# A change to a kernel

A Trainium2 kernel in Tile. Each change is traced through the code before it is run; then its result is given, and at the end why.

## The inputs

From the reference program:

~~~python
D_MODEL = 2048
BATCH = 1
SEQ = 256
DEPTH = 1
MLSTM_HEADS = 4
MLSTM_QK_DIM = 256
MLSTM_V_DIM = 512
MLSTM_QK_WIDTH = MLSTM_HEADS * MLSTM_QK_DIM
MLSTM_WIDTH = MLSTM_HEADS * MLSTM_V_DIM
CHUNK = 64
N_GATE_COLS = 4 * MLSTM_HEADS
LRU_WIDTH = D_MODEL
LRU_BLOCKS = 16
LRU_BLOCK_DIM = LRU_WIDTH // LRU_BLOCKS
LRU_C = 8.0
CONV_W = 4
CONV_LEFT = 2
N_DIR = 2
NORM_EPS = 1e-6
N_IN = 2 * MLSTM_QK_WIDTH + 3 * MLSTM_WIDTH + N_GATE_COLS + 2 * LRU_WIDTH + 2 * D_MODEL
kernel_name = "hybrid_mlstm_rglru_gated_parallel_encoder"
_drawn_inputs = setup_inputs
def setup_inputs(seed: int = 0) -> dict:
    key = jax.random.key(seed)
    ks = jax.random.split(key, 16)
    f32 = jnp.float32
    nrm = lambda k, shape, scale: jax.random.normal(k, shape, f32) * scale
    x = jax.random.normal(ks[0], (BATCH, SEQ, D_MODEL), f32)
    norm_g = 1.0 + nrm(ks[1], (DEPTH, D_MODEL), 0.02)
    w_in = nrm(ks[2], (DEPTH, D_MODEL, N_IN), D_MODEL ** -0.5)
    i_bias = nrm(ks[3], (DEPTH, 2 * MLSTM_HEADS), 0.1)
    f_bias = 3.0 + 3.0 * jax.random.uniform(ks[4], (DEPTH, 2 * MLSTM_HEADS), f32)
    b_if = jnp.concatenate([i_bias, f_bias], axis=-1)
    head_g = 1.0 + nrm(ks[5], (DEPTH, MLSTM_WIDTH), 0.02)
    conv_w = nrm(ks[6], (DEPTH, CONV_W, LRU_WIDTH), CONV_W ** -0.5)
    conv_b = nrm(ks[7], (DEPTH, LRU_WIDTH), 0.02)
    w_rg = nrm(ks[8], (DEPTH, N_DIR, 2, LRU_BLOCKS, LRU_BLOCK_DIM, LRU_BLOCK_DIM), LRU_BLOCK_DIM ** -0.5)
    b_rg = nrm(ks[9], (DEPTH, N_DIR, 2, LRU_WIDTH), 0.02)
    u = jax.random.uniform(ks[10], (DEPTH, N_DIR, LRU_WIDTH), f32, 0.9, 0.999)
    lru_lambda = jnp.log(u) - jnp.log1p(-u)
    w_branch_a = nrm(ks[11], (DEPTH, MLSTM_WIDTH, D_MODEL), MLSTM_WIDTH ** -0.5)
    w_branch_b = nrm(ks[12], (DEPTH, LRU_WIDTH, D_MODEL), LRU_WIDTH ** -0.5)
    w_out = nrm(ks[13], (DEPTH, D_MODEL, D_MODEL), D_MODEL ** -0.5)
    final_g = 1.0 + nrm(ks[14], (D_MODEL,), 0.02)
    return {"x": x, "norm_g": norm_g, "w_in": w_in, "b_if": b_if, "head_g": head_g,
            "conv_w": conv_w, "conv_b": conv_b, "w_rg": w_rg, "b_rg": b_rg,
            "lru_lambda": lru_lambda, "w_branch_a": w_branch_a, "w_branch_b": w_branch_b,
            "w_out": w_out, "final_g": final_g}
def setup_inputs(seed=0):
    import zlib
    import numpy as np
    out = dict(_drawn_inputs(seed))
    spreads = {}
    factors = {'norm_g': 4.261, 'head_g': 8.0, 'b_rg': 8.0, 'final_g': 2.783}
    for name, (base, spread) in spreads.items():
        noise = np.random.default_rng([zlib.crc32(name.encode()), seed]).standard_normal(out[name].shape)
        drawn = base * np.exp(spread * noise) if base else spread * noise
        out[name] = __import__('jax').numpy.asarray(drawn.astype(out[name].dtype))
    for name, factor in factors.items():
        out[name] = (out[name] * factor).astype(out[name].dtype)
    return out
~~~

## The kernel

This version passes the check below. Parts that the changes do not touch are left out, as marked.

~~~python
from contextlib import ExitStack
import numpy as np
import concourse.bass as bass
import concourse.tile as tile
from concourse import mybir
from concourse.masks import make_identity
from concourse._compat import with_exitstack
F32 = mybir.dt.float32
F32R = mybir.dt.float32r
AF = mybir.ActivationFunctionType
ALU = mybir.AluOpType
ACT = mybir.EngineType.Activation
P = 128
S = 256
D = 2048
KT = D // P
NB = 512
KC = 2
HP = 10000000
NH = 4
EPS = 1e-6
NEG = -1e30
S_WB, S_GB, S_GA, S_WA = [((0, 2, 4), (0, 2, 4))] * 4
S_OZ = (((4, 0), (2, 4)), ((4,), (1,)), ((4, 0), (2, 5)), ((4, 0), (0, 2)))
S_V = (((4,), (4,)), ((4,), (4,)))
S_WO = (0, 1, 2, 4)
L_WB, L_GB, L_GA, L_WA = ((0, 2, 4), (0, 2, 4)), ((0, 2, 4), (0, 2, 4)), ((0, 2, 4), (0, 2, 4)), ((0, 2, 4), (1, 3, 5))
L_WO = (0, 2, 4, 6)
LEAD = 3
H_FORMS = (4, 0)
LATE = {(st, p): (k[p], l[p]) for st, k, l in (("wb", S_WB, L_WB), ("gb", S_GB, L_GB), ("ga", S_GA, L_GA), ("wa", S_WA, L_WA))
        for p in range(2)}
LATE["wo", 0] = (S_WO, L_WO)
PLAN = (dict(Y=('c0', '', '', 'c1',),
             V=('', '', 'c2 c3', 'g0', '', '', 'g1', '', '', '', 'g2 g3',),
             O=('', '', 'e0 e1', '', '', '', 'r1', 'r0 s0',),
             X=('m0', 'm1 f0', 's1', '', 'h f1',)),
        dict(Y=('', 'c0', '', 'c1',),
             O=('', '', 'c2 g0', '', '', '', '', 'c3 g1 g2', '', 'g3', '', 'e0',),
             X=('m0', 'e1 r0 m1', '', 'r1', 's1 f0', 's0 f1', '', 'h',)))
FIRST = ('', '', 'y0', 'y1',)
PK_NORM, PK_HEAD, PK_CB, PK_CW, PK_BRG, PK_LAM = 0, 1, 2, 3, 7, 11
BLK_Q, BLK_K, BLK_V, BLK_O, BLK_Z, BLK_XB, BLK_ZB, BLK_GA, BLK_GB = 0, 2, 4, 8, 12, 16, 20, 24, 28
def f(ap):
    return ap.bitcast(F32)
@with_exitstack
def hybrid_encoder(ctx: ExitStack, tc: tile.TileContext, x, xt, pk, bif, fg, wg, wi, wr, wa, wb, wo, wq, out):
    nc = tc.nc
    pe, act, dve, pool, sp = nc.tensor, nc.scalar, nc.vector, nc.gpsimd, nc.sync
    cst = ctx.enter_context(tc.tile_pool(name="cst", bufs=1))
    slot = ctx.enter_context(tc.tile_pool(name="slot", bufs=1))
    wp = ctx.enter_context(tc.tile_pool(name="wp", bufs=1))
    hp = ctx.enter_context(tc.tile_pool(name="hp", bufs=1))
    pacc = ctx.enter_context(tc.tile_pool(name="pacc", bufs=2, space=bass.MemoryType.PSUM))
    paux = ctx.enter_context(tc.tile_pool(name="paux", bufs=1, space=bass.MemoryType.PSUM))
    uid = [0]
    def name(n):
        uid[0] += 1
        return f"{n}_{uid[0]}"
    def ct(shape, n, dt=F32):
        return cst.tile(shape, dt, tag=n, name=n)
    def sl(tag, dt=F32, cols=4096):
        return slot.tile([P, cols], dt, tag=tag, name=name("s" + tag))
    auxn = [0]
    def aux(i=None):
        if i is None:
            i = auxn[0] % 4
            auxn[0] += 1
        return paux.tile([P, NB], F32, tag=f"aux{i}", name=name("aux"))
    def acc_pair():
        t = pacc.tile([P, 2 * NB], F32, tag="acc", name=name("acc"))
        return [t[:, :NB], t[:, NB:]], t
    def urgent():
        uid[0] += 1
        return tc.high_priority(offset=HP - 30 * uid[0])
    class Cols:
        def __init__(self, tiles, width):
            self.tiles, self.width = tiles, width
        def __call__(self, a, b):
            i = a // self.width
            return self.tiles[i][:, a - i * self.width:b - i * self.width]
    queue, lanes = [], []
    last_dma, last_copy, last_sub = [None], [None], [None]
    def tick():
        if queue:
            c = queue.pop(0)
            if c is not None:
                c()
        for lane in lanes:
            for c in lane.pop(0) if lane else ():
                c()
    def drain_to(fn):
        while fn in queue:
            tick()
    def drain():
        while queue or any(lanes):
            tick()
        lanes.clear()
    first_dma = [None]
    rawn, extra = [0], [True]
    def raw_tile():
        i = rawn[0] % 7
        rawn[0] += 1
        if i < 2 and extra[0]:
            return wp.tile([P, KC * NB], F32, tag=f"sum{i}", name=name("raw"))
        return wp.tile([P, KC * NB], F32, tag="raw", name=name("raw"), bufs=5)
    sumn = [0]
    def sum_tile():
        i = sumn[0] % 3
        sumn[0] += 1
        if i < 2:
            return wp.tile([P, KC * NB], F32, tag=f"sum{i}", name=name("sum"))
        return hp.tile([P, 2 * NB], F32, tag="vhi", name=name("sum"))
    plan, at = [], [0]
    def stage(g):
        staged, kq, v, b11 = g
        with urgent():
            r1 = sum_tile()
            sp.dma_start(r1, v[:, :2 * NB])
            bh, bl = b11()
            act.copy(bh, r1[:, :NB])
            dve.tensor_sub(bl, r1[:, :NB], f(bh))
            pool.dma_start(r1, v[:, NB:3 * NB], accum_op=ALU.add)
        staged[kq] = r1, bh, bl
    def advance():
        at[0] += 1
        while plan and plan[0][0] - LEAD < at[0]:
            stage(plan.pop(0)[1])
    def load_chunk(src, dst=None, tag="w", bufs=4, parts=1, between=()):
        with urgent():
            raw = raw_tile()
            if dst is None:
                hi = wp.tile([P, KC * NB], F32R, tag=tag + "hi", name=name(tag + "hi"), bufs=bufs)
                lo = wp.tile([P, KC * NB], F32R, tag=tag + "lo", name=name(tag + "lo"), bufs=bufs)
            else:
                hi, lo = dst
            w = KC * NB // parts
            for i in range(parts):
                r = slice(i * w, (i + 1) * w)
                last_dma[0] = (act if between and i == 0 else sp).dma_start(raw[:, r], src[:, r]).ins
                if i == 0:
                    first_dma[0] = last_dma[0]
            for i in range(parts):
                r = slice(i * w, (i + 1) * w)
                if i < len(between):
                    between[i]()
                last_copy[0] = act.copy(hi[:, r], raw[:, r]).ins
                last_sub[0] = dve.tensor_sub(lo[:, r], raw[:, r], f(hi[:, r])).ins
        return hi, lo
    def block_nat(src, xhi, xlo):
        ps, _ = acc_pair()
        for kq in range(KT // KC):
            tick()
            advance()
            hi, lo = load_chunk(src[kq])
            for kk in range(KC):
                k = kq * KC + kk
                wh, wl = hi[:, kk * NB:(kk + 1) * NB], lo[:, kk * NB:(kk + 1) * NB]
                for tb in range(2):
                    o = k * S + tb * P
                    a, b = xhi(o, o + P), xlo(o, o + P)
                    pe.matmul(ps[tb], a, wh, start=(k == 0), stop=False)
                    pe.matmul(ps[tb], a, wl, start=False, stop=False)
                    pe.matmul(ps[tb], b, wh, start=False, stop=(k == KT - 1))
        return ps
    def four(v):
        return v.rearrange("p (a b) -> p a b", b=S)
    def pair(src, xhi, xlo, forms, kqs, dst, b11, epilogue, sums=None, places=None, calm=False, gsrc=None, staged={}):
        aps = []
        accs = [acc_pair()[1] for _ in range(2)]
        banks = [[v[:, :NB], v[:, NB:]] for v in accs]
        began = set()
        places = places or kqs
        rest = [kq for kq in range(KT // KC) if kq not in kqs]
        seq = [kqs[places.index(i)] if i in places else rest.pop(0) for i in range(KT // KC)]
        kl = seq[-1]
        def mm(ps, a, b, wh, wl, stop):
            pe.matmul(ps, a, wh, start=id(ps) not in began, stop=False)
            began.add(id(ps))
            pe.matmul(ps, a, wl, start=False, stop=False)
            pe.matmul(ps, b, wh, start=False, stop=stop)
        def split(hi, lo, v):
            act.copy(hi, v)
            dve.tensor_sub(lo, v, f(hi))
        def wpair():
            return [wp.tile([P, KC * NB], F32R, tag=t, name=name(t), bufs=4) for t in ("whi", "wlo")]
        def products(kq, last):
            lf, rt_ = slice(0, NB), slice(NB, 2 * NB)
            with urgent():
                if kq in staged:
                    t1, bh, bl = staged[kq]
                    r2 = raw_tile()
                    sp.dma_start(r2, gsrc[kq][:, 2 * NB:])
                    v2 = four(r2)
                    t1 = four(t1)
                    t2 = four(hp.tile([P, 2 * NB], F32, tag="vlo", name=name("t")))
                else:
                    r1, r2 = raw_tile(), raw_tile()
                    if gsrc:
                        sp.dma_start(r1, gsrc[kq][:, :2 * NB])
                        sp.dma_start(r2, gsrc[kq][:, 2 * NB:])
                    else:
                        sp.dma_start(r1, src[0][kq])
                        sp.dma_start(r2, src[1][kq])
                    bh, bl = b11()
                    split(bh, bl, r1[:, lf])
                    if sums:
                        t1, t2 = sums()
                    else:
                        t1, t2 = [four(hp.tile([P, 2 * NB], F32, tag=t, name=name("t"))) for t in ("vhi", "vlo")]
                    v1, v2 = four(r1), four(r2)
                    dve.tensor_add(t1[:, :2], v1[:, 2:], v1[:, :2])
                    dve.tensor_add(t1[:, 2:], v2[:, :2], v1[:, 2:])
                h1, l1 = wpair()
                split(four(h1), four(l1), t1)
                dve.tensor_add(t2[:, :2], t1[:, :2], v2[:, :2])
                dve.tensor_add(t2[:, 2:], v2[:, 2:], t2[:, :2])
                h2, l2 = wpair()
                split(four(h2), four(l2), t2)
                h3, l3 = wpair()
                split(h3, l3, r2)
            fm = forms[kq]
            def xb(kk, tb):
                o = (kq * KC + kk) * S + tb * P
                return xhi(o, o + P), xlo(o, o + P)
            def sf(i):
                return [v[:, i * P:(i + 1) * P] for v in fm]
            if not aps:
                aps.extend(aux(i) for i in range(4))
            p1, p5, p7, p6 = aps
            mm(p1, *xb(0, 0), bh, bl, last)
            mm(p5, *sf(0), h1[:, lf], l1[:, lf], last)
            mm(p7, *sf(2), h1[:, rt_], l1[:, rt_], last)
            mm(p6, *sf(1), h2[:, lf], l2[:, lf], last)
            mm(banks[0][1], *xb(1, 1), h2[:, rt_], l2[:, rt_], False)
            mm(banks[0][0], *xb(1, 0), h3[:, rt_], l3[:, rt_], False)
            mm(banks[1][0], *sf(3), h3[:, lf], l3[:, lf], False)
        def plain(kq, jj):
            hi, lo = load_chunk(src[jj][kq])
            for kk in range(KC):
                o = (kq * KC + kk) * S
                c = slice(kk * NB, (kk + 1) * NB)
                for tb in range(2):
                    mm(banks[jj][tb], xhi(o + tb * P, o + tb * P + P), xlo(o + tb * P, o + tb * P + P),
                       hi[:, c], lo[:, c], kq == kl and kk == KC - 1)
        last = max(places)
        for i, kq in enumerate(seq[:last + 1]):
            if gsrc:
                advance()
            if kq in kqs:
                products(kq, i == last)
            else:
                for jj in range(2):
                    if lanes or not aps:
                        tick()
                    plain(kq, jj)
        p1, p5, p7, p6 = aps
        if not dst:
            dst.extend(hp.tile([P, 2 * NB], F32, tag=t, name=name(t)) for t in ("to", "zz"))
        (d11, d21), (d12, d22) = [(v[:, :NB], v[:, NB:]) for v in dst]
        with urgent():
            act.copy(d11, p1)
            dve.tensor_add(d12, p6, d11)
            dve.tensor_add(d21, p7, d12)
            dve.tensor_sub(d12, p5, d12)
            dve.tensor_sub(d22, p5, d21)
        for jj in range(2):
            for kq in seq[last + 1:]:
                tick()
                plain(kq, jj)
            with urgent():
                dve.tensor_add(dst[jj], dst[jj], accs[jj])
                if not calm:
                    epilogue(jj)
            if calm:
                epilogue(jj)
    def halves(t, i):
        return t[:, i * 1024:i * 1024 + NB], t[:, i * 1024 + NB:(i + 1) * 1024]
    def make_form(fm, full=None, parts=None, temp=None):
        u = xp.rearrange("p a b -> p (a b)") if temp is None else temp
        if full is None:
            full = u[:, NB:2 * NB]
            hi, lo = parts
            v = full if len(hi.shape) == 2 else full.rearrange("p (k s) -> p k s", s=S)
            dve.tensor_add(v, f(hi), f(lo))
        a11, a21, a12, a22 = [full[:, i * P:(i + 1) * P] for i in range(4)]
        s1, s2, s3, s4 = [u[:, i * P:(i + 1) * P] for i in range(4)]
        dve.tensor_sub(s1, a21, a22)
        dve.tensor_sub(s2, s1, a11)
        dve.tensor_sub(s3, a11, a21)
        dve.tensor_add(s4, a12, s2)
        act.copy(fm[0], u[:, :NB])
        dve.tensor_sub(fm[1], u[:, :NB], f(fm[0]))
    def block_first(src, xhi, xlo, pre=()):
        ps, _ = acc_pair()
        for kq in range(KT // KC):
# ... lines 297 to 310 left out
        return ps
    def half_tr(src, half, after=None, turn=False):
        ps, both = acc_pair()
        for kq in range(4):
# ... lines 315 to 328 left out
    def fold(dst, both):
        t = hp.tile([P, NB], F32, tag="fold", name=name("fold"), bufs=1)
        t3 = t.rearrange("p (m s) -> p m s", m=2)
        with urgent():
            act.copy(t3, both[:, :, 1, :])
            d3 = dst if len(dst.shape) == 3 else dst.rearrange("p (m s) -> p m s", m=2)
            dve.tensor_add(d3, both[:, :, 0, :], t3)
        return dst
    def evac_split(dst_hi, dst_lo, ps):
        with urgent():
            act.copy(dst_hi, ps)
            dve.tensor_sub(dst_lo, ps, f(dst_hi))
# ... lines 341 to 346 left out
        for _ in range(11):
# ... lines 348 to 350 left out
    def hhi(a, b):
        return hl_t[:, a + a // S * S:a + a // S * S + b - a]
    def hlo(a, b):
        return hl_t[:, a + a // S * S + S:a + a // S * S + S + b - a]
# ... lines 355 to 357 left out
    def x_norm(k):
        with urgent():
            g = ng_[:, k:k + 1]
            v = xs[:, k * S:(k + 1) * S]
            act.mul(hhi(k * S, (k + 1) * S), v, g)
            dve.scalar_tensor_tensor(out=hlo(k * S, (k + 1) * S), in0=v, scalar=g,
                                     in1=f(hhi(k * S, (k + 1) * S)), op0=ALU.mult, op1=ALU.subtract)
    def x_piece(i):
        r = slice(i * 2 * S, (i + 1) * 2 * S)
        with urgent():
            sp.dma_start(xs[:, r], xt[:, r])
            x_norm(2 * i)
            x_norm(2 * i + 1)
# ... lines 371 to 375 left out
    def x_first():
        with urgent(), tc.issue_after(first_dma[0]):
            act.copy(wu, wu)
        x_norm(0)
    def x_second():
        with urgent():
            act.copy(xs[:1, 4 * S:4 * S + 1], wu[:1, :])
        x_norm(1)
# ... lines 384 to 386 left out
        pre.append(load_chunk(wi[BLK_Q][i], parts=3 - i))
# ... lines 388 to 391 left out
    def et(shape):
        n = int(np.prod(shape[1:]))
        o = eoff[0]
        eoff[0] += n
        v = est[:shape[0], o:o + n]
        if len(shape) == 3:
            v = v.rearrange("p (a b) -> p a b", b=shape[2])
        return v
    ident = ct([P, P], "ident")
# ... lines 401 to 424 left out
    rt = hp.tile([P, 2 * NB], F32R, tag="vhi", name="rt")
    st_ = hp.tile([P, 2 * NB], F32R, tag="vlo", name="st_")
# ... lines 427 to 436 left out
    NS = 48
# ... lines 438 to 442 left out
    RECT = {(0, 0): (0, P), (0, 1): (0, S), (1, 0): (0, S), (1, 1): (P, S)}
    gst = {}
    def wtv(dh, tb):
        if not wt_:
            wt_.append(sl("A"))
        return wt_[0][:, (dh * 2 + tb) * S:(dh * 2 + tb + 1) * S]
    diag = et([P, S])
    def r_load(i):
        tb, hf = i // 2, i % 2
        v = xn[:, i * 1024:(i + 1) * 1024]
        with tc.issue_after(last_dma[0]):
            sp.dma_start(v, x[tb * P:(tb + 1) * P, hf * 1024:(hf + 1) * 1024])
        act.activation(v, v, AF.Square, accum_out=ssq[:, tb, hf:hf + 1])
    def r_sum():
        for tb in range(2):
            dve.tensor_scalar(rstd[:, tb:tb + 1], ssq[:, tb, 0:1], ssq[:, tb, 1:2], 1.0 / D,
                              op0=ALU.add, op1=ALU.mult)
        dve.tensor_scalar_add(rstd, rstd, EPS)
        for tb in range(2):
            pool.tensor_tensor(rstd[:, tb:tb + 1], rstd[:, tb:tb + 1], mhalf, op=ALU.pow)
            dve.tensor_scalar_mul(diag[:, tb * P:(tb + 1) * P], ident, rstd[:, tb:tb + 1])
        dve.tensor_scalar_mul(rq, rstd, 1.0 / 16.0)
    def r_row():
        ps = aux()
        pe.matmul(ps[:, :S], ones, diag, start=True, stop=True)
        dve.tensor_copy(rbc, ps[:, :S])
    hn = []
    def x_scale(i):
        if i == 0:
            hn.append(sl("B"))
        for k in range(4 * i, 4 * i + 4):
            r = slice(k * S, (k + 1) * S)
            dve.scalar_tensor_tensor(out=hn[0][:, r], in0=xs[:, r], scalar=ng_[:, k:k + 1], in1=rbc,
                                     op0=ALU.mult, op1=ALU.mult)
    def h_renew(i):
        h4 = hl_t[:, i * 8 * S:(i + 1) * 8 * S].rearrange("p (k q s) -> p k q s", q=2, s=S)
        v = hn[0][:, i * 4 * S:(i + 1) * 4 * S].rearrange("p (k s) -> p k s", s=S)
        with urgent():
            act.copy(h4[:, :, 0, :], v)
            dve.tensor_sub(h4[:, :, 1, :], v, f(h4[:, :, 0, :]))
# ... lines 483 to 497 left out
        for tb in range(2):
# ... lines 499 to 532 left out
    def g_rows():
        aps = aux()
        for tb in range(2):
            pe.transpose(aps[:, tb * P:(tb + 1) * P], an[:, tb, :], ident)
        dve.tensor_copy(ar, aps[:, :S])
        dve.tensor_tensor_scan(mr[0:32, :], ar[0:32, :], ar[0:32, :], 0.0, op0=ALU.max, op1=ALU.max)
        dve.tensor_tensor_scan(mr[32:64, ::-1], ar[32:64, ::-1], ar[32:64, ::-1], 0.0, op0=ALU.max, op1=ALU.max)
        act.copy(arh, ar)
        dve.tensor_sub(arl, ar, f(arh))
    def g_max():
        mps = aux()
        for tb in range(2):
            pe.transpose(mps[:, tb * P:(tb + 1) * P], mr[:, tb * P:(tb + 1) * P], ident)
        mpv = mps[:, :2 * P].rearrange("p (t d r) -> p t d r", t=2, d=4)[:, :, 0:2, 0:4]
        dve.tensor_scalar_mul(negM.rearrange("p t (d c) -> p t d c", d=2), mpv, -1.0)
        dve.tensor_add(em, negM, gst["cum"])
        act.activation(em, em, AF.Exp)
# ... lines 550 to 572 left out
    def qk_block(blk, key, i, pre=()):
        ps = block_first(wi[blk], hhi, hlo, pre) if pre else None
        for m in range(2):
# ... lines 576 to 578 left out
            else:
                v = hp.tile([P, 2 * NB], F32, tag="to" if m == 0 else "zz", name=name("kt"))[:, :NB]
# ... lines 581 to 591 left out
    def s_mul(h):
        i, o = h // 2, (h % 2) * NB
        ps = aux()
        for tb in range(2):
# ... lines 596 to 604 left out
        den = hp.tile([P, 2, 2], F32, tag="den", name=name("den"), bufs=2)
# ... lines 606 to 612 left out
        rd = hp.tile([P, 2, 2], F32, tag="rd", name=name("rd"), bufs=2)
# ... lines 614 to 617 left out
        for tb in range(2):
# ... lines 619 to 625 left out
    def s_tr(h):
        pt = aux()
        for tb in range(2):
            full = 1 if tb == 0 else 0
            wf = wtv(full * 4 + h, tb)
            for sb in range(2):
                pe.transpose(pt[:, sb * S + tb * P:sb * S + (tb + 1) * P], wf[:, sb * P:(sb + 1) * P], ident)
        o = h * NB
        evac_split(pthi[:, o:o + NB], ptlo[:, o:o + NB], pt)
# ... lines 635 to 644 left out
        def taps(i):
            both = half_tr(wi[BLK_XB + j], i, h_renew if j == 0 and i == 1 else None)
            if j == 0 and i == 1:
                drain()
                rg["hs"] = sl("E")
            v = xp[:, 2 * i:2 * i + 2, 2:S + 2]
            fold(v, both)
            if j == 0:
                with urgent():
                    dve.tensor_mul(v, v, rbc2)
# ... lines 655 to 659 left out
        def conv(n):
            c = 4 * j + n
            r = slice(n * S, (n + 1) * S)
            v = xc[:, r]
            act.activation(v, xp[:, n, 0:S], AF.Identity, scale=pks[:, PK_CW, c:c + 1], bias=pks[:, PK_CB, c:c + 1])
            for t in range(1, 4):
                dve.scalar_tensor_tensor(out=v, in0=xp[:, n, t:t + S], scalar=pks[:, PK_CW + t, c:c + 1], in1=v,
                                         op0=ALU.mult, op1=ALU.add)
            act.copy(xh[:, r], v)
            dve.tensor_sub(xl[:, r], v, f(xh[:, r]))
        hv = rg["hs"][:, j * 1024:(j + 1) * 1024]
        av, iv, tv = {}, {}, {0: hv}
        st = {}
# ... lines 673 to 688 left out
        def gates(d, half):
            if half == 0:
                st["w"] = load_chunk(wr[j, d])
                av[d], iv[d] = [sl(f"C{2 * d + i}", F32, 1024) for i in range(2)]
                if d:
                    tv[d] = sl("D3", F32, 1024)
            unit(d, 2 * half)
            unit(d, 2 * half + 1)
            if half:
                dve.tensor_mul(iv[d], iv[d], xc)
        def decay(d):
            with tc.issue_after(st["a"]), tc.issue_after(last_copy[0]):
                for n in range(4):
                    r = slice(n * S, (n + 1) * S)
                    dc = d * KT + 4 * j + n
                    i = act.activation(av[d][:, r], av[d][:, r], AF.Exp, scale=c8[:, dc:dc + 1])
            st["a"] = i.ins
        def root(d):
            with tc.issue_after(st["a"]), tc.issue_after(last_copy[0]):
                st["a"] = act.activation(tv[d], tv[d], AF.Sqrt).ins
        def scan(d):
            with tc.issue_after(last_sub[0]):
                dve.scalar_tensor_tensor(out=tv[d], in0=av[d], scalar=1.0, in1=tv[d], op0=ALU.add, op1=ALU.mult)
                dve.tensor_mul(tv[d], tv[d], iv[d])
                for n in range(4):
                    r = slice(n * S, (n + 1) * S)
                    if d == 0:
                        dve.tensor_tensor_scan(hv[:, r], av[d][:, r], tv[d][:, r], 0.0, op0=ALU.mult, op1=ALU.add)
                    else:
                        dve.tensor_tensor_scan(iv[d][:, r][:, ::-1], av[d][:, r][:, ::-1], tv[d][:, r][:, ::-1], 0.0,
                                               op0=ALU.mult, op1=ALU.add)
        def both_ways():
            with tc.issue_after(last_sub[0]):
                dve.tensor_add(hv, hv, iv[1])
# ... lines 723 to 743 left out
    def h_parts(kq):
        h4 = hl_t[:, kq * 4 * S:(kq + 1) * 4 * S].rearrange("p (k q s) -> p k q s", q=2, s=S)
        return [h4[:, :, q, :] for q in range(2)]
    def forms_h(kq):
        make_form(hf[kq], parts=h_parts(kq), temp=rg["hs"][:, 3072:])
    def b11_head(h):
        if h < 3:
            return yas["l"][:, 2048:2560], yas["l"][:, 2560:3072]
        return pthi[:, :NB], ptlo[:, :NB]
    def sums_head(h):
        if h % 2 == 0:
            return lambda: (xp[:, :, 2:S + 2], four(hp.tile([P, 2 * NB], F32, tag="zz", name=name("t"))))
    def values(h):
# ... lines 757 to 761 left out
        dst = []
        def epi(jj):
            if jj:
                v = yas["h"][:, 3072:], yas["l"][:, 3072:]
            else:
                v = [hp.tile([P, 2 * NB], F32R, tag=t, name=name(t)) for t in ("vhi", "vlo")]
            vals[h + jj] = v
            act.copy(v[0], dst[jj])
            dve.tensor_sub(v[1], dst[jj], f(v[0]))
        kqs, places = S_V[h // 2]
# ... lines 772 to 774 left out
    def head(h):
        vhi, vlo = vals[h]
        yah, yal = yas["h"], yas["l"]
        def epi_oz(jj):
            to, zz = dst
            if jj == 0:
                act.activation(to, to, AF.Sigmoid)
            else:
                act.activation(zz, zz, AF.Silu)
                dve.tensor_mul(zz, zz, to)
        dst = []
        kqs, places = S_OZ[h]
# ... lines 787 to 789 left out
        sq = hp.tile([P, 2], F32, tag="sq", name=name("sq"), bufs=2)
# ... lines 791 to 833 left out
    def form(x, kq, i, **kw):
        fslot[x, kq] = halves(fm_t[0], i)
        make_form(fslot[x, kq], **kw)
    def h_form(kq, i):
        form("h", kq, i, parts=h_parts(kq))
    def ya_form(kq, i):
        form("a", kq, i, parts=[t(kq * NB, (kq + 1) * NB) for t in (yah, yal)])
    def forms(x):
        return {kq: v for (n, kq), v in fslot.items() if n == x}
    for kq, v in hf.items():
# ... lines 844 to 848 left out
    for j in range(4):
        for i in range(2):
            both = half_tr(wi[BLK_ZB + j], i)
            if i == 0:
                zt = hp.tile([P, 2 * NB], F32, tag="zz" if j else "vhi", name=name("zt"))
                sg = hp.tile([P, 2 * NB], F32, tag="to" if j else "vlo", name=name("sg"))
# ... lines 855 to 865 left out
        for kq in (2 * j, 2 * j + 1):
# ... lines 867 to 872 left out
    def b11():
        nb11[0] += 1
        v = hp.tile([P, 2 * NB], F32R, tag=("to", "zz")[nb11[0] % 2], name=name("b11"))
        return v[:, :NB], v[:, NB:]
    extra[0] = False
    late, n = {}, 0
    for w, (st, p) in enumerate(LATE):
        kqs, places = LATE[st, p]
        staged, gsrc = {}, {}
        for kq in kqs:
            gsrc[kq] = wq[n]
            n += 1
        for place, kq in sorted(zip(places, kqs)):
            if w or place:
                plan.append((w * 8 + place + (8 if st == "wo" else 0), (staged, kq, gsrc[kq], b11)))
        late[st, p] = dict(gsrc=gsrc, staged=staged)
    sgb = sl("E")
    sgv = [sgb[:, j * 1024:(j + 1) * 1024] for j in range(4)]
    for p in range(2):
        pair((wb[2 * p], wb[2 * p + 1]), ybh, ybl, forms("b"), S_WB[p], sgv[2 * p:2 * p + 2], b11, lambda jj: None, None, L_WB[p], **late["wb", p])
    for fn in early[1:]:
        fn()
    for p in range(2):
        gb = [sl(f"D{2 * p + i}", F32, 1024) for i in range(2)]
        def epi_gb(jj, p=p, gb=gb):
            act.activation(gb[jj], gb[jj], AF.Sigmoid)
            dve.tensor_mul(sgv[2 * p + jj], sgv[2 * p + jj], gb[jj])
        pair((wi[BLK_GB + 2 * p], wi[BLK_GB + 2 * p + 1]), hhi, hlo, forms("h"), S_GB[p], gb, b11, epi_gb, None, L_GB[p], **late["gb", p])
    ga = []
    for p in range(2):
        ga += [sl(f"C{2 * p + i}", F32, 1024) for i in range(2)]
        def epi_ga(jj, p=p):
            act.activation(ga[2 * p + jj], ga[2 * p + jj], AF.Sigmoid)
        pair((wi[BLK_GA + 2 * p], wi[BLK_GA + 2 * p + 1]), hhi, hlo, forms("h"), S_GA[p], ga[2 * p:], b11, epi_ga, None, L_GA[p], **late["ga", p])
    for i, kq in enumerate(k_ya[1:]):
        ya_form(kq, 1 + i)
    m_t = sl("HL", F32R, 8192)
    mh, ml = Cols([m_t[:, :4096]], 4096), Cols([m_t[:, 4096:]], 4096)
    for p in range(2):
        wd = [sl(f"D{2 * p + i}", F32, 1024) for i in range(2)]
        def fin_m(j, half):
            pt = aux()
            for i in range(2):
                m = half * 2 + i
                for tb in range(2):
                    pe.transpose(pt[:, i * S + tb * P:i * S + (tb + 1) * P],
                                 ga[j][:, tb * NB + m * P:tb * NB + (m + 1) * P], ident)
            o = j * 1024 + half * NB
            evac_split(mh(o, o + NB), ml(o, o + NB), pt)
        def epi_wa(jj, p=p, wd=wd):
            j = 2 * p + jj
            dve.tensor_mul(ga[j], ga[j], wd[jj])
            dve.tensor_add(ga[j], ga[j], sgv[j])
            if jj:
                queue.extend([None] * (1 - p))
                queue.extend([lambda i=i, h=h: fin_m(i, h) for i in (2 * p, 2 * p + 1) for h in range(2)])
        pair((wa[2 * p], wa[2 * p + 1]), yah, yal, forms("a"), S_WA[p], wd, b11, epi_wa, None, L_WA[p], calm=True, **late["wa", p])
    y = sl("A")
    fgt = sl("PT")
# ... lines 932 to 937 left out
    ys = ct([P, 4], "ys")
    def out_piece(tb, a, b, col, ps, last=False):
        v = y[:, tb * D + a:tb * D + b]
        q = sqs[:, tb * NB:tb * NB + b - a]
        dve.tensor_add(v, v, ps)
        if last:
            s_, t_ = ys[:, tb:tb + 1], ys[:, 2 + tb:3 + tb]
            dve.reduce_sum(t_, yss[:, tb, :], axis=mybir.AxisListType.X)
            dve.scalar_tensor_tensor(out=q, in0=v, scalar=1.0 / D, in1=v, op0=ALU.mult, op1=ALU.mult,
                                     accum_out=yss[:, tb, 4:5])
            act.activation(s_, yss[:, tb, 4:5], AF.Sqrt, bias=t_)
            dve.reciprocal(s_, s_)
        else:
            act.activation(q, v, AF.Square, scale=D ** -0.5, accum_out=yss[:, tb, col:col + 1])
            dve.tensor_mul(v, v, fgs[:, a:b])
    ps = block_nat(wo[2], mh, ml)
    for tb in range(2):
        out_piece(tb, 2 * NB, 3 * NB, 2, ps[tb])
    et_ = sl("E", F32R)
    mf_ = {kq: halves(et_, i) for i, kq in enumerate(S_WO)}
    for kq in S_WO:
        make_form(mf_[kq], parts=[t(kq * NB, (kq + 1) * NB) for t in (mh, ml)])
    dst = [sl(f"D{jj}", F32, 1024) for jj in range(2)]
    def epi_wo(jj):
        for tb in range(2):
            out_piece(tb, jj * NB, (jj + 1) * NB, jj, dst[jj][:, tb * NB:(tb + 1) * NB])
    pair((wo[0], wo[1]), mh, ml, mf_, S_WO, dst, b11, epi_wo, None, L_WO, **late["wo", 0])
    lw = sl("B", F32R)
    ch = []
    for kq in range(8):
        if kq < 4:
            ch.append(load_chunk(wo[3][kq], dst=[sl(f"C{kq}", F32R, 1024), lw[:, kq * 1024:(kq + 1) * 1024]]))
        else:
            ch.append(load_chunk(wo[3][kq]))
    for tb, a, b, col in ((0, 0, NB, 3), (1, 0, S, 3), (1, S, NB, 4)):
        ps = aux()[:, :b - a]
        for k in range(KT):
            hi, lo = ch[k // KC]
            c = (k % KC) * NB
# ... lines 977 to 995 left out
def _chunks(w):
    n = w.shape[1] // NB
    return np.ascontiguousarray(
        w.reshape(KT // KC, KC, P, n, NB).transpose(3, 0, 2, 1, 4).reshape(n, KT // KC, P, KC * NB))
def _pairs(c, j, kqs, n=1):
    for kq in kqs:
        u, v = c[j, kq].copy(), c[j + n, kq].copy()
        c[j, kq] = np.concatenate([u[:, :NB], v[:, :NB]], axis=1)
        c[j + n, kq] = np.concatenate([v[:, NB:], u[:, NB:]], axis=1)
def _halves(w):
    n = w.shape[1] // NB
    return np.ascontiguousarray(
        w.reshape(4, 4, P, n, 2, S).transpose(3, 4, 0, 2, 1, 5).reshape(n, 8, P, 4 * S))
def kernel(**inputs):
# ... lines 1010 to 1014 left out
    for lo, hi, a0 in ((BLK_Q + 1, BLK_V, 512), (BLK_XB, BLK_GA, 8208)):
        wi[lo:hi] = _halves(w_in[:, a0:a0 + (hi - lo) * NB])
    wa, wb, wo = (_chunks(a[n][0]) for n in ("w_branch_a", "w_branch_b", "w_out"))
    wq = []
    for (st, p), (kqs, _) in LATE.items():
        c, j = {"wb": (wb, 0), "gb": (wi, BLK_GB), "ga": (wi, BLK_GA), "wa": (wa, 0), "wo": (wo, 0)}[st]
        for kq in kqs:
# ... lines 1022 to 1046 left out
    args = [nc.dram_tensor(n, v.shape, mybir.dt.from_np(v.dtype), kind="ExternalInput").ap()
            for n, v in arrays.items()]
    args.append(nc.dram_tensor("out", (S, D), F32, kind="ExternalOutput").ap())
# ... lines 1050 to 1054 left out
~~~

## The check

Each version is built for the chip and then run in the instruction-level simulator with its race detector on. The run must end, and the outputs must be finite and agree with the reference within bounds. A version can fail by a data race, a semaphore race, a deadlock, NaN or inf, wrong values, a read of memory that it has not written, or a refusal by the build. The simulator fills memory that was never written with NaN and refuses most reads of bytes that still belong to an earlier tile. Tile gives a tile its slot at its first write; tiles of one tag take their slots in the order in which the code first writes them, while other ready work may be reordered; a deadlock over slots is found when the kernel is built.

## Change 1, to the kernel above

~~~diff
--- before.py
+++ after.py
@@ -1,4 +1,4 @@
-from contextlib import ExitStack
+from contextlib import ExitStack, contextmanager
 import numpy as np
 import concourse.bass as bass
 import concourse.tile as tile
@@ -26,11 +26,12 @@
 S_WO = (0, 1, 2, 4)
 L_WB, L_GB, L_GA, L_WA = ((0, 2, 4), (0, 2, 4)), ((0, 2, 4), (0, 2, 4)), ((0, 2, 4), (0, 2, 4)), ((0, 2, 4), (1, 3, 5))
 L_WO = (0, 2, 4, 6)
-LEAD = 3
 H_FORMS = (4, 0)
 LATE = {(st, p): (k[p], l[p]) for st, k, l in (("wb", S_WB, L_WB), ("gb", S_GB, L_GB), ("ga", S_GA, L_GA), ("wa", S_WA, L_WA))
         for p in range(2)}
 LATE["wo", 0] = (S_WO, L_WO)
+STEP = 0.2267
+E_SPLIT, E_RAW, E_SUM, E_B11, E_B11D, E_OUT, E_NEXT = 6.0, 14.0, 26.0, 15.0, 7.0, 0.3, 1.2
 PLAN = (dict(Y=('c0', '', '', 'c1',),
              V=('', '', 'c2 c3', 'g0', '', '', 'g1', '', '', '', 'g2 g3',),
              O=('', '', 'e0 e1', '', '', '', 'r1', 'r0 s0',),
@@ -79,6 +80,20 @@
         def __call__(self, a, b):
             i = a // self.width
             return self.tiles[i][:, a - i * self.width:b - i * self.width]
+    now, ranks = [None], []
+    traced = nc.cur_bb.bb.instructions
+    @contextmanager
+    def rank(t):
+        n = len(traced)
+        yield
+        if now[0] is not None:
+            ranks.extend((now[0] + t, len(ranks) + i, v) for i, v in enumerate(traced[n:]))
+    def order():
+        for e in (nc.vector.engine, nc.scalar.engine, nc.sync.engine, nc.gpsimd.engine, nc.tensor.engine):
+            row = [v for _, _, v in sorted((r for r in ranks if r[2].engine == e), key=lambda r: r[:2])]
+            for a, b in zip(row, row[1:]):
+                tc.add_manual_dep(b, a.name, mybir.DependencyInfo(mybir.DependencyClass.NoSync,
+                                                                  mybir.DependencyReason.DATA), reason="order")
     queue, lanes = [], []
     last_dma, last_copy, last_sub = [None], [None], [None]
     def tick():
@@ -97,35 +112,6 @@
             tick()
         lanes.clear()
     first_dma = [None]
-    rawn, extra = [0], [True]
-    def raw_tile():
-        i = rawn[0] % 7
-        rawn[0] += 1
-        if i < 2 and extra[0]:
-            return wp.tile([P, KC * NB], F32, tag=f"sum{i}", name=name("raw"))
-        return wp.tile([P, KC * NB], F32, tag="raw", name=name("raw"), bufs=5)
-    sumn = [0]
-    def sum_tile():
-        i = sumn[0] % 3
-        sumn[0] += 1
-        if i < 2:
-            return wp.tile([P, KC * NB], F32, tag=f"sum{i}", name=name("sum"))
-        return hp.tile([P, 2 * NB], F32, tag="vhi", name=name("sum"))
-    plan, at = [], [0]
-    def stage(g):
-        staged, kq, v, b11 = g
-        with urgent():
-            r1 = sum_tile()
-            sp.dma_start(r1, v[:, :2 * NB])
-            bh, bl = b11()
-            act.copy(bh, r1[:, :NB])
-            dve.tensor_sub(bl, r1[:, :NB], f(bh))
-            pool.dma_start(r1, v[:, NB:3 * NB], accum_op=ALU.add)
-        staged[kq] = r1, bh, bl
-    def advance():
-        at[0] += 1
-        while plan and plan[0][0] - LEAD < at[0]:
-            stage(plan.pop(0)[1])
     def load_chunk(src, dst=None, tag="w", bufs=4, parts=1, between=()):
         with urgent():
             raw = raw_tile()
@@ -135,23 +121,24 @@
             else:
                 hi, lo = dst
             w = KC * NB // parts
-            for i in range(parts):
-                r = slice(i * w, (i + 1) * w)
-                last_dma[0] = (act if between and i == 0 else sp).dma_start(raw[:, r], src[:, r]).ins
-                if i == 0:
-                    first_dma[0] = last_dma[0]
-            for i in range(parts):
-                r = slice(i * w, (i + 1) * w)
-                if i < len(between):
-                    between[i]()
-                last_copy[0] = act.copy(hi[:, r], raw[:, r]).ins
-                last_sub[0] = dve.tensor_sub(lo[:, r], raw[:, r], f(hi[:, r])).ins
+            with rank(-E_RAW):
+                for i in range(parts):
+                    r = slice(i * w, (i + 1) * w)
+                    last_dma[0] = (act if between and i == 0 else sp).dma_start(raw[:, r], src[:, r]).ins
+                    if i == 0:
+                        first_dma[0] = last_dma[0]
+            with rank(-E_SPLIT):
+                for i in range(parts):
+                    r = slice(i * w, (i + 1) * w)
+                    if i < len(between):
+                        between[i]()
+                    last_copy[0] = act.copy(hi[:, r], raw[:, r]).ins
+                    last_sub[0] = dve.tensor_sub(lo[:, r], raw[:, r], f(hi[:, r])).ins
         return hi, lo
     def block_nat(src, xhi, xlo):
         ps, _ = acc_pair()
         for kq in range(KT // KC):
             tick()
-            advance()
             hi, lo = load_chunk(src[kq])
             for kk in range(KC):
                 k = kq * KC + kk
@@ -159,13 +146,38 @@
                 for tb in range(2):
                     o = k * S + tb * P
                     a, b = xhi(o, o + P), xlo(o, o + P)
-                    pe.matmul(ps[tb], a, wh, start=(k == 0), stop=False)
-                    pe.matmul(ps[tb], a, wl, start=False, stop=False)
-                    pe.matmul(ps[tb], b, wh, start=False, stop=(k == KT - 1))
+                    with rank(0):
+                        pe.matmul(ps[tb], a, wh, start=(k == 0), stop=False)
+                        pe.matmul(ps[tb], a, wl, start=False, stop=False)
+                        pe.matmul(ps[tb], b, wh, start=False, stop=(k == KT - 1))
+                    now[0] += 3 * STEP
         return ps
     def four(v):
         return v.rearrange("p (a b) -> p a b", b=S)
-    def pair(src, xhi, xlo, forms, kqs, dst, b11, epilogue, sums=None, places=None, calm=False, gsrc=None, staged={}):
+    def split(hi, lo, v):
+        act.copy(hi, v)
+        dve.tensor_sub(lo, v, f(hi))
+    rawn, late = [0], [False]
+    def raw_tile(n=6):
+        return wp.tile([P, KC * NB], F32, tag="raw", name=name("raw"), bufs=n)
+    sumn = [0]
+    def sum_tile():
+        i = sumn[0] % 3
+        sumn[0] += 1
+        if i < 2:
+            return wp.tile([P, KC * NB], F32, tag=f"sum{i}", name=name("sum"))
+        return hp.tile([P, 2 * NB], F32, tag="vhi", name=name("sum"))
+    def stage(staged, kq, v, b11, t):
+        with urgent():
+            r1 = sum_tile()
+            with rank(t - E_SUM):
+                sp.dma_start(r1, v[:, :2 * NB])
+            bh, bl = b11()
+            with rank(t - E_B11):
+                split(bh, bl, r1[:, :NB])
+                pool.dma_start(r1, v[:, NB:3 * NB], accum_op=ALU.add)
+        staged[kq] = r1, bh, bl
+    def pair(src, xhi, xlo, forms, kqs, dst, b11, epilogue, sums=None, places=None, calm=False, gsrc=None, staged=None):
         aps = []
         accs = [acc_pair()[1] for _ in range(2)]
         banks = [[v[:, :NB], v[:, NB:]] for v in accs]
@@ -175,50 +187,53 @@
         seq = [kqs[places.index(i)] if i in places else rest.pop(0) for i in range(KT // KC)]
         kl = seq[-1]
         def mm(ps, a, b, wh, wl, stop):
-            pe.matmul(ps, a, wh, start=id(ps) not in began, stop=False)
-            began.add(id(ps))
-            pe.matmul(ps, a, wl, start=False, stop=False)
-            pe.matmul(ps, b, wh, start=False, stop=stop)
-        def split(hi, lo, v):
-            act.copy(hi, v)
-            dve.tensor_sub(lo, v, f(hi))
+            with rank(0):
+                pe.matmul(ps, a, wh, start=id(ps) not in began, stop=False)
+                began.add(id(ps))
+                pe.matmul(ps, a, wl, start=False, stop=False)
+                pe.matmul(ps, b, wh, start=False, stop=stop)
+            if now[0] is not None:
+                now[0] += 3 * STEP
         def wpair():
             return [wp.tile([P, KC * NB], F32R, tag=t, name=name(t), bufs=4) for t in ("whi", "wlo")]
         def products(kq, last):
             lf, rt_ = slice(0, NB), slice(NB, 2 * NB)
             with urgent():
-                if kq in staged:
-                    t1, bh, bl = staged[kq]
+                if gsrc and kq in staged:
+                    r1, bh, bl = staged[kq]
                     r2 = raw_tile()
-                    sp.dma_start(r2, gsrc[kq][:, 2 * NB:])
-                    v2 = four(r2)
-                    t1 = four(t1)
+                    with rank(-E_RAW):
+                        sp.dma_start(r2, gsrc[kq][:, 2 * NB:])
+                    v2, t1 = four(r2), four(r1)
                     t2 = four(hp.tile([P, 2 * NB], F32, tag="vlo", name=name("t")))
                 else:
                     r1, r2 = raw_tile(), raw_tile()
-                    if gsrc:
-                        sp.dma_start(r1, gsrc[kq][:, :2 * NB])
-                        sp.dma_start(r2, gsrc[kq][:, 2 * NB:])
-                    else:
-                        sp.dma_start(r1, src[0][kq])
-                        sp.dma_start(r2, src[1][kq])
+                    a, b = (gsrc[kq][:, :2 * NB], gsrc[kq][:, 2 * NB:]) if gsrc else (src[0][kq], src[1][kq])
+                    with rank(-E_RAW):
+                        sp.dma_start(r1, a)
+                        sp.dma_start(r2, b)
                     bh, bl = b11()
-                    split(bh, bl, r1[:, lf])
+                    with rank(-E_SPLIT):
+                        split(bh, bl, r1[:, lf])
                     if sums:
                         t1, t2 = sums()
                     else:
                         t1, t2 = [four(hp.tile([P, 2 * NB], F32, tag=t, name=name("t"))) for t in ("vhi", "vlo")]
                     v1, v2 = four(r1), four(r2)
-                    dve.tensor_add(t1[:, :2], v1[:, 2:], v1[:, :2])
-                    dve.tensor_add(t1[:, 2:], v2[:, :2], v1[:, 2:])
+                    with rank(-E_SPLIT):
+                        dve.tensor_add(t1[:, :2], v1[:, 2:], v1[:, :2])
+                        dve.tensor_add(t1[:, 2:], v2[:, :2], v1[:, 2:])
                 h1, l1 = wpair()
-                split(four(h1), four(l1), t1)
-                dve.tensor_add(t2[:, :2], t1[:, :2], v2[:, :2])
-                dve.tensor_add(t2[:, 2:], v2[:, 2:], t2[:, :2])
+                with rank(-E_SPLIT):
+                    split(four(h1), four(l1), t1)
+                    dve.tensor_add(t2[:, :2], t1[:, :2], v2[:, :2])
+                    dve.tensor_add(t2[:, 2:], v2[:, 2:], t2[:, :2])
                 h2, l2 = wpair()
-                split(four(h2), four(l2), t2)
+                with rank(-E_SPLIT + 3 * STEP):
+                    split(four(h2), four(l2), t2)
                 h3, l3 = wpair()
-                split(h3, l3, r2)
+                with rank(-E_SPLIT + 6 * STEP):
+                    split(h3, l3, r2)
             fm = forms[kq]
             def xb(kk, tb):
                 o = (kq * KC + kk) * S + tb * P
@@ -245,8 +260,6 @@
                        hi[:, c], lo[:, c], kq == kl and kk == KC - 1)
         last = max(places)
         for i, kq in enumerate(seq[:last + 1]):
-            if gsrc:
-                advance()
             if kq in kqs:
                 products(kq, i == last)
             else:
@@ -259,21 +272,29 @@
             dst.extend(hp.tile([P, 2 * NB], F32, tag=t, name=name(t)) for t in ("to", "zz"))
         (d11, d21), (d12, d22) = [(v[:, :NB], v[:, NB:]) for v in dst]
         with urgent():
-            act.copy(d11, p1)
-            dve.tensor_add(d12, p6, d11)
-            dve.tensor_add(d21, p7, d12)
-            dve.tensor_sub(d12, p5, d12)
-            dve.tensor_sub(d22, p5, d21)
+            with rank(E_OUT):
+                act.copy(d11, p1)
+            with rank(E_OUT + E_NEXT):
+                dve.tensor_add(d12, p6, d11)
+            with rank(E_OUT + 2 * E_NEXT):
+                dve.tensor_add(d21, p7, d12)
+            with rank(E_OUT + 3 * E_NEXT):
+                dve.tensor_sub(d12, p5, d12)
+            with rank(E_OUT + 4 * E_NEXT):
+                dve.tensor_sub(d22, p5, d21)
         for jj in range(2):
             for kq in seq[last + 1:]:
                 tick()
                 plain(kq, jj)
             with urgent():
-                dve.tensor_add(dst[jj], dst[jj], accs[jj])
-                if not calm:
+                with rank(E_OUT):
+                    dve.tensor_add(dst[jj], dst[jj], accs[jj])
+                with rank(E_OUT + 1.5):
+                    if not calm:
+                        epilogue(jj)
+            if calm:
+                with rank(E_OUT + 1.5):
                     epilogue(jj)
-            if calm:
-                epilogue(jj)
     def halves(t, i):
         return t[:, i * 1024:i * 1024 + NB], t[:, i * 1024 + NB:(i + 1) * 1024]
     def make_form(fm, full=None, parts=None, temp=None):
@@ -874,7 +895,7 @@
         nb11[0] += 1
         v = hp.tile([P, 2 * NB], F32R, tag=("to", "zz")[nb11[0] % 2], name=name("b11"))
         return v[:, :NB], v[:, NB:]
-    extra[0] = False
+    now[0] = 0.0
     late, n = {}, 0
     for w, (st, p) in enumerate(LATE):
         kqs, places = LATE[st, p]
@@ -882,16 +903,14 @@
         for kq in kqs:
             gsrc[kq] = wq[n]
             n += 1
-        for place, kq in sorted(zip(places, kqs)):
-            if w or place:
-                plan.append((w * 8 + place + (8 if st == "wo" else 0), (staged, kq, gsrc[kq], b11)))
         late[st, p] = dict(gsrc=gsrc, staged=staged)
     sgb = sl("E")
     sgv = [sgb[:, j * 1024:(j + 1) * 1024] for j in range(4)]
     for p in range(2):
         pair((wb[2 * p], wb[2 * p + 1]), ybh, ybl, forms("b"), S_WB[p], sgv[2 * p:2 * p + 2], b11, lambda jj: None, None, L_WB[p], **late["wb", p])
     for fn in early[1:]:
-        fn()
+        with rank(0):
+            fn()
     for p in range(2):
         gb = [sl(f"D{2 * p + i}", F32, 1024) for i in range(2)]
         def epi_gb(jj, p=p, gb=gb):
@@ -905,7 +924,8 @@
             act.activation(ga[2 * p + jj], ga[2 * p + jj], AF.Sigmoid)
         pair((wi[BLK_GA + 2 * p], wi[BLK_GA + 2 * p + 1]), hhi, hlo, forms("h"), S_GA[p], ga[2 * p:], b11, epi_ga, None, L_GA[p], **late["ga", p])
     for i, kq in enumerate(k_ya[1:]):
-        ya_form(kq, 1 + i)
+        with rank(0):
+            ya_form(kq, 1 + i)
     m_t = sl("HL", F32R, 8192)
     mh, ml = Cols([m_t[:, :4096]], 4096), Cols([m_t[:, 4096:]], 4096)
     for p in range(2):
@@ -915,10 +935,13 @@
             for i in range(2):
                 m = half * 2 + i
                 for tb in range(2):
-                    pe.transpose(pt[:, i * S + tb * P:i * S + (tb + 1) * P],
-                                 ga[j][:, tb * NB + m * P:tb * NB + (m + 1) * P], ident)
+                    with rank(0):
+                        pe.transpose(pt[:, i * S + tb * P:i * S + (tb + 1) * P],
+                                     ga[j][:, tb * NB + m * P:tb * NB + (m + 1) * P], ident)
+            now[0] += 2 * STEP
             o = j * 1024 + half * NB
-            evac_split(mh(o, o + NB), ml(o, o + NB), pt)
+            with rank(E_OUT):
+                evac_split(mh(o, o + NB), ml(o, o + NB), pt)
         def epi_wa(jj, p=p, wd=wd):
             j = 2 * p + jj
             dve.tensor_mul(ga[j], ga[j], wd[jj])
@@ -952,16 +975,20 @@
             dve.tensor_mul(v, v, fgs[:, a:b])
     ps = block_nat(wo[2], mh, ml)
     for tb in range(2):
-        out_piece(tb, 2 * NB, 3 * NB, 2, ps[tb])
+        with rank(E_OUT):
+            out_piece(tb, 2 * NB, 3 * NB, 2, ps[tb])
     et_ = sl("E", F32R)
     mf_ = {kq: halves(et_, i) for i, kq in enumerate(S_WO)}
     for kq in S_WO:
-        make_form(mf_[kq], parts=[t(kq * NB, (kq + 1) * NB) for t in (mh, ml)])
+        with rank(-2.0):
+            make_form(mf_[kq], parts=[t(kq * NB, (kq + 1) * NB) for t in (mh, ml)])
     dst = [sl(f"D{jj}", F32, 1024) for jj in range(2)]
     def epi_wo(jj):
         for tb in range(2):
             out_piece(tb, jj * NB, (jj + 1) * NB, jj, dst[jj][:, tb * NB:(tb + 1) * NB])
     pair((wo[0], wo[1]), mh, ml, mf_, S_WO, dst, b11, epi_wo, None, L_WO, **late["wo", 0])
+    order()
+    now[0] = None
     lw = sl("B", F32R)
     ch = []
     for kq in range(8):
~~~

### Trace

1. Hunks, in diff order.
 - Import of `contextmanager`; `LEAD` removed; `STEP = 0.2267` and the `E_*` offsets added.
 - `now`, `ranks`, `rank(t)`, `order()` added: each ranked instruction gets a key `now + t`, and `order()` chains consecutive instructions of one engine with NoSync edges.
 - Old `raw_tile`, `sum_tile`, `plan`, `stage`, `advance` removed; new `raw_tile` (tag `raw`, 6 slots), `sum_tile`, `stage`, `split`.
 - `load_chunk`: DMA ranked -14, split ranked -6. `block_nat`: matmuls ranked 0, `now` advances.
 - `pair`: matmuls ranked 0, `products` splits from -6, evacuation of aux banks from +0.3 in steps of 1.2, accumulator add +0.3, epilogue +1.8.
 - Tail: `now[0] = 0.0` replaces `extra[0] = False`; `plan.append` removed; `early`, `ya_form`, `fin_m`, `out_piece`, `make_form` ranked; `order()` after the `wo` pair.

2. Names. `raw_tile` is now defined after `load_chunk`, but a closure looks it up at call time, and the first printed call (`pre.append(load_chunk(...))`) comes after both. `late` is first `[False]`, then rebound by `late, n = {}, 0` before `late[st, p] = ...`. `block_nat` and `fin_m` do `now[0] += ...` unguarded; the printed calls fall between `now[0] = 0.0` and `now[0] = None`. The part-hidden bodies of `block_first`, `half_tr`, `values` and `head` are not judged. Closed.

3. Does losing `plan` break the values? `stage` has no caller, so `staged` is empty and `if gsrc and kq in staged` is false. The other branch loads `gsrc[kq][:, :2 * NB]` and `gsrc[kq][:, 2 * NB:]`, then forms `v1[:, 2:] + v1[:, :2]` and `v2[:, :2] + v1[:, 2:]`. That is columns 0..NB plus NB..2NB, and NB..2NB plus 2NB..3NB, exactly what the accumulating DMA formed from `v[:, NB:3 * NB]`. The sums agree.

4. Space. Tag `raw` goes from 5 to 6 slots of 4 KiB, while `sum0` and `sum1` are no longer allocated by a printed live line. The total shrinks by 4 KiB per partition.

5. Do the new chains contradict slot order for `whi`/`wlo` (4 slots)? A `plain` chunk is 4 `mm` calls of 0.6801, so 2.72; `products` is 7 calls, 4.76, and takes three slots. At a pair boundary at time T, the accumulator add has key T+0.3. Next-pair splits keyed below that are product 0 (T-6, T-5.32, T-4.64) and the plain chunk at T+4.76-6 = T-1.24; the second plain is at T+1.48. That is four slots, and their earlier owners are read by matmuls of the previous pair. No wait on the add. Closed for the boundaries that start with a product.

6. Tensor order. All tensor instructions have t = 0 and `now` never falls, with ties kept by sequence number. The chain on that engine is therefore code order, from the first `wb` matmul to the last `wo` matmul. Before this change, a blocked transpose need not have fixed the order of other ready work; now it does.

7. `early` and `ya_form` at rank 0 sort before the preceding accumulator add at +0.3. They read `h_parts` or `yah`/`yal` and write form tiles whose old readers are earlier matmuls; nothing there needs that add. Closed on the printed lines.

8. `fin_m` inside the `wa` pair, p = 1. At the end of p = 0, `queue.extend([None] * 1)` and four lambdas are queued: [None, f(0,0), f(0,1), f(1,0), f(1,1)]. For p = 1, places (1,3,5) and kqs (0,2,4) give `seq` = [1, 0, 3, 2, 5, 4, 6, 7], `last` = 5. At i = 0 the block is plain and `aps` is empty, so two ticks take None and f(0,0). Then `products` fills `aps` with aux0..aux3 as p1, p5, p7, p6. With `lanes` cleared, the next tick is in `for kq in seq[last + 1:]`, directly after the evacuation lines.

9. Keys there, with T the time at the end of the last product. `act.copy(d11, p1)`: T+0.3. DVE: `d12` from p6 T+1.5; `d21` from p7 T+2.7; `d12` from p5 T+3.9; `d22` from p5 T+5.1.
 f(0,1): transposes at T, `now` becomes T+0.4534, so `evac_split` is keyed T+0.753, on both ACT and DVE. Then a plain chunk brings `now` to T+3.174. f(1,0): transposes at T+3.174, evacuation at T+3.174+0.453+0.3 = T+3.927.

10. Question: does any evacuation precede the DVE read that frees its bank? `fin_m` calls `aux()`, tag `aux{auxn % 4}`, one slot each, so `pt` needs the matching `aps` tile fully read. Let a be the index of f(0,0); its start cannot be counted because callers are left out, so all four cases are run. f(0,1) has a+1.
 - a = 0: aux1 = p5, freed by `d22` at T+5.1; evacuation sub at T+0.753.
 - a = 1: aux2 = p7, freed at T+2.7; sub at T+0.753.
 - a = 2: aux3 = p6, freed at T+1.5; sub at T+0.753.
 - a = 3: aux0 = p1, freed by ACT at T+0.3, before the ACT copy at T+0.753: fine. But f(1,0) then takes aux1 = p5, last read by `d22` at T+5.1, while its sub is keyed T+3.927.

11. The cycle. The chain makes the freeing DVE instruction (`d22`, or the p6/p7 add) come after `dve.tensor_sub(dst_lo, ps, f(dst_hi))` of `fin_m`. That sub reads `pt` and so needs the transposes. The transposes need the aux slot, which is freed only after the chained instruction. `urgent()` gives priority but removes no edge. Every a closes a cycle. If `lanes` were non-empty instead, the ticks at place 2 would put `fin_m` transposes in the tensor chain before later products of p1..p6, whose banks must finish before the slot frees: also a cycle.

12. Remaining places. `make_form` at -2.0 after `block_nat`: the evacuations run in ticks 0..3 of eight, well before the block's end minus 2. The epilogue of `wo` is ranked after its add. No further fault is needed.

13. Weighing. The slot cycle holds for every aux phase and on every schedule, since the added edges are unconditional; an ordering cycle over slots is found when the kernel is built. No data race or value fault was found ahead of it. Remaining doubt: whether `nc.cur_bb.bb.instructions` is a live list, so that edges are really recorded. Forecast: deadlock at build.

Verdict before the run: it deadlocks (chance of passing: 5 in 100).

### Result

The version deadlocked.

~~~text
DeadlockException: Deadlock detected!
Tile sA_1871_8280 (needed by I-8282, InstDMACopy from kernel.py::956) is waiting for a slot of tag 'A' of pool 'slot' (bufs=1); all of that tag's slots are held by sA_292_1509.
Tile sPT_1872_8281 (needed by I-8283, InstDMACopy from kernel.py::957) is waiting for a slot of tag 'PT' of pool 'slot' (bufs=1); all of that tag's slots are held by sPT_1042_4947.
Tile acc_1692_7581 (needed by I-7629, InstMatmult from kernel.py::191) is waiting for a slot of tag 'acc' of pool 'pacc' (bufs=2); all of that tag's slots are held by acc_1604_7231, acc_1691_7580.
Tile raw_1739_7751 (needed by I-7753, InstDMACopy from kernel.py::214) is waiting for a slot of tag 'raw' of pool 'wp' (bufs=6); all of that tag's slots are held by raw_1714_7650, raw_1718_7668, raw_1719_7669, raw_1730_7714, raw_1734_7732, raw_1738_7750.
If the tiles on a line above must be live at the same time, raise bufs= for their tag or give some of them another tag.
  line 1077, in kernel: with tile.TileContext(nc, schedule_with_timeline_sim=True) as tc:
~~~

## Trying a fix

`I-7629` is the first `mm` on `banks[1][0]` of `wa` p=0; it waits for `acc_1604`, held until the last `ga` add at T+0.3. The two `ya_form` calls share key T. `rank` reads `len(ranks)` lazily while `extend` grows the list, so the first form's seven instructions get offsets 0, 2, ..., 12; the second starts at 7. Its opening add, overwriting `full`, is chained before the first form's `s4` add (8), which still reads `full`: a cycle. A fixed base restores code order, also for the four `wo` forms. Steps 10 and 11 hold as a later cycle. Another: in `wo`, `last` = 6, so the jj=0 add (T+3.02) precedes `d22` (T+5.1), which reads its destination. `E_NEXT = 0.1` ends evacuation at T+0.7, before both consumers.

~~~diff
--- before.py
+++ after.py
@@ -32,5 +32,5 @@
 LATE["wo", 0] = (S_WO, L_WO)
 STEP = 0.2267
-E_SPLIT, E_RAW, E_SUM, E_B11, E_B11D, E_OUT, E_NEXT = 6.0, 14.0, 26.0, 15.0, 7.0, 0.3, 1.2
+E_SPLIT, E_RAW, E_SUM, E_B11, E_B11D, E_OUT, E_NEXT = 6.0, 14.0, 26.0, 15.0, 7.0, 0.3, 0.1
 PLAN = (dict(Y=('c0', '', '', 'c1',),
              V=('', '', 'c2 c3', 'g0', '', '', 'g1', '', '', '', 'g2 g3',),
@@ -88,5 +88,6 @@
         yield
         if now[0] is not None:
-            ranks.extend((now[0] + t, len(ranks) + i, v) for i, v in enumerate(traced[n:]))
+            base = len(ranks)
+            ranks.extend((now[0] + t, base + i, v) for i, v in enumerate(traced[n:]))
     def order():
         for e in (nc.vector.engine, nc.scalar.engine, nc.sync.engine, nc.gpsimd.engine, nc.tensor.engine):
~~~

Equal keys now keep code order, so neither `ya_form` nor the `wo` forms can overwrite a shared temporary too early. The evacuation keys become T+0.3 to T+0.7, below the first `fin_m` evacuation at T+0.753 and the `wo` add at T+3.02. They depend only on matmuls up to T, so the move adds no reverse wait on printed lines. No tile or slot is added. The remaining risk is a left-out closure or an ordering fault in the final blocks. Chance of passing: 77 in 100.

The patched version passed the check.

The run confirms that the patched orders build and pass; it was not run on a chip. The patch cures the fault, keeps the change and gives up only the 1.2 spacing. Neither hunk ran alone, so the run does not tell what each does by itself. The line that sets `k_ya` is left out; that two forms are made there is inferred from the three entries of `S_WA`, of which one form is made earlier. The patch's margin for all four values of a rests on T+0.7 against T+0.753. "They depend only on matmuls up to T" is too narrow: `act.copy(d11, p1)` also needs the slot of `dst`.

## Why change 1 failed

The rule is the code's: an added edge may not oppose a data edge or a slot edge. `order()` adds its edges whatever those say. Before the change no keys existed; `urgent()` set only a priority, so an instruction that waited did not bar the ready one that would release it. The second rule: keys in one destination must follow its reads and writes, here `d22` before the first `wo` add.

On a chip. The build stops while the instructions are being ordered, so no program exists and nothing reaches a chip.

The trace in hindsight. Right outcome, but by a later cycle than the one reported. Steps 10 and 11 hold on the printed numbers, for the second `wa` pair, yet the build stalls in the first one.

Step 7 was wrong to call the place "Closed on the printed lines": the forms indeed do not need the accumulator add, but they share `xp` as scratch, and their tied keys were not numbered by hand. Step 12, "No further fault is needed", skipped the four tied `make_form` calls and the `wo` add.

In the patched version `d22` is keyed T+0.7, before T+0.753, so the auxiliary-bank cycle is gone for all four values of a, and the pass does not tell which one holds. The stall showed that the recorded edges are live, which settles the doubt of step 13.

To carry over. When a change adds order edges sorted by computed keys, evaluate the tie-break number by hand, including a lazy `len` of the list being extended, and check that no chained pair, tied or not, opposes a data edge, scratch reuse or a slot release.
